# A change to a kernel

A Trainium2 kernel in raw Bass. Each change is traced through the code before it is run; then its result is given, and at the end why.

## The inputs

From the reference program:

~~~python
D_MODEL = 1024
BATCH = 1
SEQ = 512
DEPTH = 2
N_A = DEPTH // 2
N_B = DEPTH - N_A
N_META = 16
POOL_WINDOWS = (2, 4, 8, 16)
N_POOL_GROUPS = len(POOL_WINDOWS)
POOL_GROUP_DIM = D_MODEL // N_POOL_GROUPS
MAX_WINDOW = max(POOL_WINDOWS)
N_HEADS = 8
QK_NOPE_DIM = 128
QK_ROPE_DIM = 64
V_HEAD_DIM = 128
Q_LORA_RANK = 384
KV_LORA_RANK = 256
ROPE_THETA = 10000.0
ATTN_SCALE = (QK_NOPE_DIM + QK_ROPE_DIM) ** -0.5
Q_BLOCK = 128
N_EXPERT_GROUPS = 4
EXPERTS_PER_GROUP = 8
N_EXPERTS = N_EXPERT_GROUPS * EXPERTS_PER_GROUP
TOP_K_IN_GROUP = 2
D_EXPERT = 256
MOE_GROUP_ROWS = 256
RMS_EPS = 1e-6
NEG_INF = -1e30
RG_WIDTH = D_MODEL // 2
RG_BLOCKS = 8
RG_BLOCK = RG_WIDTH // RG_BLOCKS
CONV_WIDTH = 4
RG_C = 8.0
GLA_HEADS = 4
GLA_VDIM = D_MODEL // 2
GLA_KDIM = GLA_VDIM // 2
GLA_HK = GLA_KDIM // GLA_HEADS
GLA_HV = GLA_VDIM // GLA_HEADS
GLA_LOWRANK = 16
GLA_GATE_TAU = 16.0
GLA_CHUNK = 64
EVEN_IN = 2 * RG_WIDTH + 2 * GLA_KDIM + 2 * GLA_VDIM + GLA_LOWRANK
def setup_inputs(seed=0):
    out = dict(first_inputs(seed))
    for name, value in second_inputs(seed + 1).items():
        if name != "x":
            out[name + "_2"] = value
    return out
def setup_inputs(seed=0):
    import zlib
    import numpy as np
    out = dict(_drawn_inputs(seed))
    spreads = {}
    factors = {'b_norm': 5.401,
     'b_q_norm': 5.091,
     'kv_norm': 3.217,
     'kv_lat_norm': 3.559,
     'router_g_bias': 4.789,
     'ev_conv_b_2': 3.733,
     'ev_rg_ba_2': 64.0,
     'ev_rg_bx_2': 35.915,
     'ev_gla_w_up_2': 3.919,
     'ev_gla_b_up_2': 8.0,
     'ev_gla_norm_g_2': 6.846,
     'od_b_f_2': 38.208,
     'od_q_norm_g_2': 8.0,
     'od_k_norm_g_2': 8.0,
     'mlp_b1_2': 4.284,
     'mlp_b2_2': 2.949}
    for name, (base, spread) in spreads.items():
        noise = np.random.default_rng([zlib.crc32(name.encode()), seed]).standard_normal(out[name].shape)
        drawn = base * np.exp(spread * noise) if base else spread * noise
        out[name] = __import__('jax').numpy.asarray(drawn.astype(out[name].dtype))
    for name, factor in factors.items():
        out[name] = (out[name] * factor).astype(out[name].dtype)
    return out
~~~

## The kernel

This version passes the check below. Parts that the changes do not touch are left out, as marked.

~~~python
import concourse.bass as bass
from concourse import mybir
from contextlib import ExitStack
F32 = mybir.dt.float32
F32R = mybir.dt.float32r
I32 = mybir.dt.int32
ALU = mybir.AluOpType
ACT = mybir.ActivationFunctionType
AX = mybir.AxisListType
P = 128
D = 1024
DK = D // P
SEQ, META = 512, 16
XT = SEQ // P
KEYS = SEQ + META
# ... lines 16 to 18 left out
HALF = 512
# ... lines 20 to 26 left out
HEADS, NOPE, ROPE, VD = 8, 128, 64, 128
QR, KVR = 384, 256
MLA_SCALE = (NOPE + ROPE) ** -0.5
# ... lines 30 to 35 left out
    def step(self, *label, by=1):
        self.n += by
        if label:
            self.mark(*label)
        return self.sem, by
# ... lines 41 to 56 left out
        self.A, self.V, self.T, self.G, self.S = (
            self.counter(n) for n in ("scalar_done", "vector_done", "tensor_done", "gpsimd_done", "sync_done"))
# ... lines 59 to 62 left out
    def after(self, *label, i=None, lag=0):
        if label not in self.marks:
            assert not self.marks.get("complete"), label
            return self.A.sem, 1
        key, n, loop = self.marks[label]
        p = self.counter(key)
        if i is None:
            return p.sem, n
        k = self.marks.get(loop, 0)
        return p.sem, n - lag * k + i * k
    def at(self, name, shape, offset, dtype=F32):
        size = 4
        for s in shape[1:]:
            size *= s
        assert offset % 32 == 0 and offset + size <= self.nc.sbuf_usable_end, (name, offset, size)
        self.end = offset + (size + 31) // 32 * 32
        return self.nc.alloc_sbuf_tensor_at(name, shape, dtype, offset=offset)
# ... lines 80 to 103 left out
def const(k, name, rows=P):
    at, w = _C[name]
    return k.CONST[0:rows, at:at + w]
def param(k, name, i=0, n=None, rows=P):
    at, w = _R[name]
# ... lines 109 to 111 left out
def flat(k, a, b, rows=P):
    return k.PS[0:rows, :, :].rearrange("p a b -> p (a b)")[:, a:b]
# ... lines 114 to 158 left out
def norm_scalar(k, act, name, tiles, mode):
# ... lines 160 to 166 left out
    for t in tiles if mode else []:
        c0, w = tile_col(t)
        for half in range(2):
# ... lines 170 to 173 left out
            if mode == "pair":
                act.activation(k.XH[:, rows, c0:c0 + w], src[:, :, 0:w], ACT.Copy).then_inc(
                    *k.A.step(name, "hi", t, half))
            elif mode == "pool":
                c0, w = (2 * META + t * P, P) if t < XT else (META, META)
                act.activation(k.XP[:, rows, c0:c0 + w], src[:, :, 0:w], ACT.Copy).then_inc(
                    *k.A.step(name, "out", t, half))
            else:
                if t >= 2:
                    act.wait_ge(*k.after(name, "logits", t - 2))
                act.activation(k.XF[:, t % 2, rows, :], src, ACT.Copy).then_inc(*k.A.step(name, "out", t, half))
def norm_vector(k, dve, name, tiles, mode, gain):
# ... lines 186 to 190 left out
    def lows(t):
        c0, w = tile_col(t)
        for half in range(2):
# ... lines 194 to 196 left out
            dve.wait_ge(*k.after(name, "hi", t, half))
            dve.tensor_tensor(k.XL[:, rows, c0:c0 + w], src[:, :, 0:w], k.XH[:, rows, c0:c0 + w].bitcast(F32),
                              ALU.subtract).then_inc(*k.V.step(name, "out", t, half))
    for t in tiles:
        if t >= 2:
            dve.wait_ge(*k.after(name, "turned", t - 2, 1))
# ... lines 203 to 211 left out
def norm_tensor(k, pe, name, tiles):
    for t in tiles:
        pe.wait_ge(*k.after(name, "xn", t))
        for half in range(2):
# ... lines 216 to 221 left out
            mm.then_inc(*k.T.step(name, "turned", t, half))
# ... lines 223 to 227 left out
def pool_gpsimd(k, pool):
    load_counts(k, pool)
    pool.memset(k.XP[:, :, 0:META], 0.0).then_inc(*k.G.step())
    pool.memset(k.PA[:, :, :], 0.0).then_inc(*k.G.step())
    pool.memset(k.PB[:, :, :], 0.0).then_inc(*k.G.step("pads"))
def pool_scalar(k, act):
    norm_scalar(k, act, "pool", range(XT + 1), "pool")
    split_high(k, act, LOOK)
    for g in range(4):
        act.wait_ge(*k.after("pooled", g))
        act.activation(k.XH[:, 2 * g:2 * g + 2, 0:SEQ], k.PL[:, :, META:KEYS], ACT.Copy).then_inc(*k.A.step())
        act.activation(k.XH[:, 2 * g:2 * g + 2, SEQ:KEYS], k.PL[:, :, 0:META], ACT.Copy).then_inc(
            *k.A.step("pool hi", g))
def pool_vector(k, dve):
# ... lines 242 to 246 left out
    for g in range(4):
# ... lines 248 to 250 left out
        for level in range(g + 1):
# ... lines 252 to 254 left out
            dve.tensor_tensor(nxt[:, :, META:META + KEYS], cur[:, :, META:META + KEYS],
                              cur[:, :, META - d:META - d + KEYS], ALU.add).then_inc(*k.V.step())
# ... lines 257 to 259 left out
        dve.tensor_tensor(out[:, :, META:META + KEYS], cur[:, :, META:META + KEYS],
                          k.RC[:, g:g + 1, :].to_broadcast([P, 2, KEYS]), ALU.mult).then_inc(*k.V.step())
        dve.wait_ge(*k.V.now())
        if g:
            dve.wait_ge(*k.after("pool hi", g - 1))
# ... lines 265 to 267 left out
        dve.wait_ge(*k.after("pool hi", g))
# ... lines 269 to 273 left out
    for t in range(XT + 1):
        n = tile_col(t)[1]
        for half in range(2):
# ... lines 277 to 283 left out
            dve.tensor_tensor(k.H[0:n, t, cols], k.H[0:n, t, cols], k.TMP[0:n, 0, :], ALU.add).then_inc(*k.V.step())
# ... lines 285 to 309 left out
        mm = pe.matmul(k.PS[:, 4, t * w:(t + 1) * w], k.XF[:, t % 2, j, :], k.WR[:, j, :], start=(j == 0), stop=(j == DK - 1))
# ... lines 311 to 318 left out
        mm = pe.matmul(out, const(k, "upper"), k.PICK[:, t, :], start=(t == 0), stop=True)
    for t in range(T):
        mm = pe.matmul(k.PS[:, 6, 0:NE], const(k, "ones"), k.PICK[:, t, :], start=(t == 0), stop=(t == T - 1))
    mm.then_inc(*k.T.step("ranked", L))
def route_scalar(k, act, L, T):
    norm_scalar(k, act, f"route{L}", range(T), "router")
    act.wait_ge(*k.after("group logits", L))
    act.activation(k.EG[:, 0:T, :], k.DG[:, 0:T, :], ACT.Exp).then_inc(*k.A.step("group exp", L))
    act.wait_ge(*k.after("gap", L))
    act.activation(k.E2[:, 0:T], k.GAP[:, 0:T], ACT.Exp).then_inc(*k.A.step("gap exp", L))
# ... lines 329 to 336 left out
def route_vector(k, dve, L, T):
# ... lines 338 to 340 left out
    V = k.V
# ... lines 342 to 345 left out
    at, _ = _R["rbias"]
    bias = k.PARAM[:, at + L * w:at + (L + 1) * w].unsqueeze(1).to_broadcast([P, T, w])
    dve.tensor_tensor(lg, k.PS[:, 4, 0:T * w].rearrange("p (t w) -> p t w", t=T), bias, ALU.add).then_inc(*V.step())
# ... lines 349 to 357 left out
    at, _ = _C["rev"]
# ... lines 359 to 366 left out
    for n, hit in enumerate((k.HIT1[:, 0:T, :], k.HIT2[:, 0:T, :])):
        top = k.RM[:, 2 + n, 0:T]
        dve.wait_ge(*V.now())
        dve.tensor_reduce(top, le, AX.X, ALU.max).then_inc(*V.step())
        dve.wait_ge(*V.now())
        dve.tensor_tensor(hit, le, bc(top, NE), ALU.is_equal).then_inc(*V.step())
# ... lines 373 to 378 left out
    at, _ = _C["valid"]
# ... lines 380 to 392 left out
    cnt, nb, end = k.CNT[:, 0, :], k.CNT[:, 1, :], k.CNT[:, 2, :]
# ... lines 394 to 400 left out
    dve.tensor_tensor_scan(end, const(k, "ones")[:, 0:NE], nb, 0.0, ALU.mult, ALU.add).then_inc(*V.step())
# ... lines 402 to 417 left out
    at, _ = _C["absent"]
# ... lines 419 to 425 left out
    at, _ = _C["blocks"]
# ... lines 427 to 480 left out
def loop_high(k, act, c0, q, i):
# ... lines 482 to 487 left out
    act.activation(k.WH[s % SPLIT_SLOTS][:, :], k.RAW[(c0 + q) % RAW_SLOTS][:, :], ACT.Copy).then_inc(*k.A.step("high", c0 + q))
def loop_low(k, dve, c0, q, i):
# ... lines 490 to 493 left out
    dve.wait_ge(*k.after("high", c0 + q, i=i, lag=0))
# ... lines 495 to 499 left out
def loop_pair(k, pe, c0, q, i):
    lag = 1 if q < LOOK else 0
    pe.wait_ge(*k.after("high", c0 + q, i=i, lag=lag))
# ... lines 503 to 505 left out
def moe_tensor(k, pe, L, c0):
    s0 = k.SPLIT_NO[c0]
    T = k.T
    pe.wait_ge(*k.after("moe prologue high", L))
    pe.wait_ge(*k.after("moe prologue low", L))
    with pe.Fori(0, NBLK // BODY) as i:
        T.enter(i)
        def turn(j):
            pe.wait_ge(*k.after("gathered", L, j, i=i, lag=0 if j else 1))
            pe.wait_ge(*k.after("moe x lo", L, (j - 1) % BODY, i=i, lag=0 if j else 1))
            for f in range(DK):
                mm = pe.transpose(flat(k, f * P, f * P + P), k.XG[:, j % 2, f * P:(f + 1) * P], const(k, "ident"))
                if f == 3:
                    mm.then_inc(*T.step("moe turned", L, j, 0))
            mm.then_inc(*T.step("moe turned", L, j, 1))
        for j in range(BODY):
# ... lines 522 to 540 left out
            mm.then_inc(*T.step("hidden turned", L, j))
# ... lines 542 to 554 left out
def moe_scalar(k, act, L, c0):
    A = k.A
    split_high(k, act, c0 - 1)
    act.wait_ge(*k.after("used", k.SPLIT_NO[c0] - 1))
    for q in range(LOOK):
        act.wait_ge(*k.after("raw", c0 + q, i=0))
        s = (k.SPLIT_NO[c0] + q) % SPLIT_SLOTS
        act.activation(k.WH[s][:, :], k.RAW[(c0 + q) % RAW_SLOTS][:, :], ACT.Copy).then_inc(*A.step("moe prologue high", L))
    with act.Fori(0, NBLK // BODY) as i:
        A.enter(i)
        def x_high(j):
            for half in range(2):
                act.wait_ge(*k.after("moe turned", L, j, half, i=i))
                act.wait_ge(*k.after("gate up", L, (j - 1) % BODY, i=i, lag=0 if j else 1))
                act.activation(k.XGH[:, 4 * half:4 * half + 4, :].rearrange("p a b -> p (a b)"), k.PS[:, half, :],
                               ACT.Copy).then_inc(*A.step("moe x hi", L, j, half))
        x_high(0)
        for j in range(BODY):
# ... lines 573 to 580 left out
            act.wait_ge(*k.after("hidden turned", L, j, i=i))
            act.wait_ge(*k.after("down", L, (j - 1) % BODY, **prev))
            act.activation(k.HTH[:, :, :].rearrange("p a b -> p (a b)"), k.PS[:, 3, 0:DE], ACT.Copy).then_inc(
# ... lines 584 to 587 left out
            act.activation(k.YB[:, j % 2, 0:HALF], k.PS[:, 4, :], ACT.Copy).then_inc(*A.step("moe y", L, j, 0))
# ... lines 589 to 592 left out
def moe_vector(k, dve, L, c0):
    V = k.V
    split_low(k, dve, c0 - 1)
    dve.wait_ge(*k.after("moe prologue high", L))
# ... lines 597 to 602 left out
    with dve.Fori(0, NBLK // BODY) as i:
        V.enter(i)
        def x_low(j):
            for half in range(2):
                dve.wait_ge(*k.after("moe x hi", L, j, half, i=i))
# ... lines 608 to 611 left out
        for j in range(BODY):
# ... lines 613 to 616 left out
            dve.wait_ge(*k.after("hidden turned", L, (j - 1) % BODY, **prev))
# ... lines 618 to 620 left out
            dve.wait_ge(*k.after("hidden hi", L, j, i=i))
# ... lines 622 to 627 left out
            dve.tensor_copy(k.YB[:, j % 2, HALF:D], k.PS[:, 5, :]).then_inc(*V.step("moe y", L, j, 1))
# ... lines 629 to 636 left out
def moe_gpsimd(k, pool, L, c0):
# ... lines 638 to 653 left out
    if L == 0:
        for n, p in enumerate(xg[1:] + ys):
            pool.dma_start(k.PRIME[:, n, :], k.dram["const"][:, 0:8]).then_inc(*p.step(by=16))
    gather(0, 0)
    with pool.Fori(0, NBLK // BODY) as i:
        for p in xg + ys + [G]:
            p.enter(i)
        for j in range(BODY):
            pool.wait_ge(*k.after("moe turned", L, (j - 1) % BODY, 1, i=i, lag=0 if j else 1))
# ... lines 663 to 691 left out
def high(k, act, dst, src, *label):
    act.activation(dst, src, ACT.Copy).then_inc(*k.A.step(*label))
def low(k, dve, dst, src, hi, *label):
    dve.tensor_tensor(dst, src, hi.bitcast(F32), ALU.subtract).then_inc(*k.V.step(*label))
# ... lines 696 to 713 left out
    at, _ = _C[name]
    h = ROPE // 2
    return k.CONST[:, at + t0 * h:at + (t0 + nt) * h].rearrange("p (t f) -> p t f", t=nt)
def latent_tensor(k, pe, *_):
# ... lines 718 to 734 left out
    pe.wait_ge(*k.after("c normed"))
    pe.wait_ge(*k.after("k turned by position"))
    for t in range(XT + 1):
# ... lines 738 to 744 left out
        pe.transpose(k.PS[:, b, 2 * P:2 * P + n], k.KRD[0:n, t, :], k.CONST[0:n, 0:n]).then_inc(*k.T.step("ck turned", t))
# ... lines 746 to 781 left out
def latent_scalar(k, act, *_):
# ... lines 783 to 786 left out
    for t in range(XT + 1):
        n = tile_col(t)[1]
        act.wait_ge(*k.after("c", t))
        act.activation(k.CB[0:n, t, :], k.PS[0:n, 4 + t % 4, 0:CWID], ACT.Copy).then_inc(*k.A.step("c copied", t))
# ... lines 791 to 794 left out
    act.activation(k.RT[:, 0:XT + 1], k.SS[:, 0:XT + 1], ACT.Sqrt, scale=1.0 / KVR, bias=const(k, "eps")).then_inc(
        *k.A.step("c root"))
    split_high(k, act, c + 3)
    for t in range(XT + 1):
        c0, n = tile_col(t)
        act.wait_ge(*k.after("ck turned", t))
        src = k.PS[:, t % 4, 0:2 * P].rearrange("p (a c) -> p a c", a=2)[:, :, 0:n]
        high(k, act, k.CKH[:, :, c0:c0 + n], src, "ck hi", t)
        act.activation(k.KR[:, c0:c0 + n], k.PS[:, t % 4, 2 * P:2 * P + n], ACT.Copy).then_inc(*k.A.step("kr", t))
    for r in range(2 * HEADS + 2 * (XT + 1)):
        if r == 2 * HEADS:
            split_high(k, act, c + 3 + LOOK)
        if r % 2 == 0:
            dst, src = kv_place(k, r)
            act.wait_ge(*k.after("kv", r))
            act.activation(dst, src, ACT.Copy).then_inc(*k.A.step("kv out", r))
def latent_vector(k, dve, *_):
# ... lines 812 to 814 left out
    for t in range(XT + 1):
        dve.wait_ge(*k.after("latent", "turned", t, 1))
# ... lines 817 to 821 left out
    for t in range(XT + 1):
        dve.scalar_tensor_tensor(out=k.CN[:, t, :], in0=k.CB[:, t, 0:KVR], scalar=k.RS[:, t:t + 1], in1=param(k, "kvrow"),
                                 op0=ALU.mult, op1=ALU.mult).then_inc(*k.V.step("c normed"))
# ... lines 825 to 827 left out
    dve.tensor_copy(k.KRD[:, :, ROPE:P], k.KRD[:, :, 0:ROPE]).then_inc(*k.V.step("k turned by position"))
# ... lines 829 to 841 left out
def query_tensor(k, pe, *_):
# ... lines 843 to 856 left out
    for t in range(XT):
        pe.wait_ge(*k.after("cq normed", t))
        for f in range(3):
            mm = pe.transpose(k.PS[:, t, f * P:(f + 1) * P], k.CQN[:, t, f * P:(f + 1) * P], const(k, "ident"))
        mm.then_inc(*k.T.step("cq turned", t))
    wh, wl = chunk_pair(k, pe, c + 2)
    for t in range(XT):
        pe.wait_ge(*k.after("cq lo", t))
        for f in range(3):
            w = slice(f * HALF, f * HALF + HALF)
# ... lines 867 to 870 left out
    for t in range(XT):
        pe.wait_ge(*k.after("qr rotated", t))
        for f in range(4):
            mm = pe.transpose(k.PS[:, t, f * P:(f + 1) * P], k.QRB[:, t % 2, f * P:(f + 1) * P], const(k, "ident"))
        mm.then_inc(*k.T.step("qr turned", t))
# ... lines 876 to 887 left out
def query_scalar(k, act, *_):
# ... lines 889 to 896 left out
    act.activation(k.RT[:, 0:XT], k.SS[:, 0:XT], ACT.Sqrt, scale=1.0 / QR, bias=const(k, "eps")).then_inc(*k.A.step("cq root"))
    split_high(k, act, c + 3)
    for t in range(XT):
        act.wait_ge(*k.after("cq turned", t))
        high(k, act, k.CQH[:, :, t * P:(t + 1) * P], k.PS[:, t, 0:QR].rearrange("p (a c) -> p a c", a=3), "cq hi", t)
    for t in range(XT):
        act.wait_ge(*k.after("qr turned", t))
        act.activation(k.QRT[:, :, t * P:(t + 1) * P], k.PS[:, t, :].rearrange("p (a c) -> p a c", a=4), ACT.Copy).then_inc(
            *k.A.step("qr out", t))
    split_high(k, act, c + 4)
    for h in range(HEADS):
# ... lines 908 to 910 left out
        act.activation(k.QN[:, h, :], k.PS[:, 4 + h % 4, :], ACT.Copy).then_inc(*k.A.step("qn out", h))
def query_vector(k, dve, *_):
# ... lines 913 to 919 left out
    for t in range(XT):
        dve.scalar_tensor_tensor(out=k.CQN[:, t, :], in0=k.PS[:, 4 + t, 0:QR], scalar=k.RS[:, t:t + 1], in1=param(k, "qrow"),
                                 op0=ALU.mult, op1=ALU.mult).then_inc(*k.V.step("cq normed", t))
    split_low(k, dve, c + 3)
    for t in range(XT):
        dve.wait_ge(*k.after("cq hi", t))
        cols = slice(t * P, (t + 1) * P)
        low(k, dve, k.CQL[:, :, cols], k.PS[:, t, 0:QR].rearrange("p (a c) -> p a c", a=3), k.CQH[:, :, cols], "cq lo", t)
    for t in range(XT):
        dve.wait_ge(*k.after("qr", t))
        if t >= 2:
            dve.wait_ge(*k.after("qr turned", t - 2))
# ... lines 932 to 939 left out
def mla_span(u):
    h, i = divmod(u, XT)
    a = (2 * (u % 2)) * HALF + HALF - P * (i + 1)
    return h, i, a, P * (i + 1) + META
UNITS = HEADS * XT
def attend_tensor(k, pe, *_):
    def scores(u):
        h, i, a, n = mla_span(u)
        if u >= 2:
            pe.wait_ge(*k.after("prob", u - 2))
        q, keys = slice(i * P, (i + 1) * P), slice(0, (i + 1) * P)
        r = slice(64 * (h % 2), 64 * (h % 2) + 64)
        out = flat(k, a, a + n - META)
        pe.matmul(out, k.QN[:, h, q], k.KT[:, h, keys], start=True, stop=False)
        pe.matmul(out, k.QRT[r, h // 2, q], k.KR[r, keys], start=False, stop=False)
        pe.matmul(flat(k, a + n - META - P, a + n - META), const(k, "ident"), const(k, "future"), start=False, stop=True)
# ... lines 956 to 970 stand in the diff
            pe.wait_ge(*k.after("o lo", u - 2))
# ... lines 972 to 1004 stand in the diff
        h, i, a, n = mla_span(u)
        dve.wait_ge(*k.after("scores", u))
        if u >= 2:
            dve.wait_ge(*k.after("prob", u - 2))
        dve.wait_ge(*V.now())
        dve.tensor_reduce(k.TOP[:, u % 2:u % 2 + 1], flat(k, a, a + n), AX.X, ALU.max).then_inc(*V.step())
# ... lines 1011 to 1033 stand in the diff
            wh, wl = chunk_pair(k, pe, c + 2 * half + q)
            for t in range(XT):
                for f in range(4):
                    w = slice(f * HALF, f * HALF + HALF)
                    mm = products(pe, k.PS[:, 4 * half + t, :], ah[:, 4 * q + f, t * P:(t + 1) * P],
                                  al[:, 4 * q + f, t * P:(t + 1) * P], wh[:, w], wl[:, w],
# ... lines 1040 to 1045 left out
def attout_tensor(k, pe):
    rows_tensor(k, pe, "att rows", k.FIRST[("attout",)], k.OTH, k.OTL)
def attout_scalar(k, act):
    split_high(k, act, k.FIRST[("attout",)] + 3)
def attout_vector(k, dve):
    split_low(k, dve, k.FIRST[("attout",)] + 3)
    for half in range(2):
        for t in range(XT):
            dve.wait_ge(*k.after("att rows", half, t))
            cols = slice(half * HALF, half * HALF + HALF)
            dve.tensor_tensor(k.H[:, t, cols], k.H[:, t, cols], k.PS[:, 4 * half + t, :], ALU.add).then_inc(*k.V.step())
def last_scalar(k, act):
    norm_scalar(k, act, "last", range(XT), None)
def last_vector(k, dve):
# ... lines 1060 to 1063 left out
    for t in range(XT):
        dve.scalar_tensor_tensor(out=k.H[:, t, :], in0=k.H[:, t, :], scalar=k.RS[:, t:t + 1], in1=row(k, "final"),
# ... lines 1066 to 1068 left out
def ada_scalar(k, act, s):
# ... lines 1070 to 1072 left out
    for f in range(DK):
# ... lines 1074 to 1076 left out
        high(k, act, k.XH[:, f, 0:SEQ], k.UT[:, f % 2, :], "u hi", s, f)
def ada_vector(k, dve, s):
# ... lines 1079 to 1082 left out
    for q in range(2 * DK):
        f, half = divmod(q, 2)
# ... lines 1085 to 1097 left out
    at, _ = _R["adab"]
# ... lines 1099 to 1104 left out
    dve.scalar_tensor_tensor(out=g, in0=flat(k, 2 * HALF, 4 * HALF), scalar=1.0, in1=g, op0=ALU.add, op1=ALU.add).then_inc(
        *k.V.step())
    dve.wait_ge(*k.V.now())
    for f in range(DK):
        def u(f):
            dve.wait_ge(*k.after("x turned", s, f))
# ... lines 1111 to 1116 left out
        if f + 1 < DK:
            if f >= 1:
                dve.wait_ge(*k.after("u hi", s, f - 1))
            u(f + 1)
        dve.wait_ge(*k.after("u hi", s, f))
        low(k, dve, k.XL[:, f, 0:SEQ], k.UT[:, f % 2, :], k.XH[:, f, 0:SEQ], "u lo", s, f)
def ada_tensor(k, pe, s):
# ... lines 1124 to 1126 left out
    for m in range(2 * DK):
        pe.matmul(k.PS[:, 0, m:m + 1], k.ACC[:, m * P:(m + 1) * P], const(k, "ones")[:, 0:1], start=True, stop=True)
    for half in range(2):
        mm = pe.matmul(k.PS[:, 2 + half, :], const(k, "ones"), k.ACC[:, 2 * D + half * HALF:2 * D + (half + 1) * HALF],
# ... lines 1131 to 1134 left out
def turn_x(k, pe, s, f):
    if f >= 4:
        pe.wait_ge(*k.after("u", s, f - 4))
    for t in range(XT):
        mm = pe.transpose(k.PS[:, 4 + f % 4, t * P:(t + 1) * P], k.H[:, t, f * P:(f + 1) * P], const(k, "ident"))
    mm.then_inc(*k.T.step("x turned", s, f))
def residual(k, dve, half, t, y, s, n):
    cols = slice(half * HALF, half * HALF + HALF)
# ... lines 1143 to 1146 left out
    dve.scalar_tensor_tensor(out=k.H[:, t, cols], in0=k.H[:, t, cols], scalar=ALPHA, in1=tmp,
                             op0=ALU.mult, op1=ALU.add).then_inc(*k.V.step())
def layernorm_vector(k, dve, s):
    V = k.V
    k.V.mark("row done", f"gate{s}")
    for t in range(XT):
        for half in range(2):
            dve.bn_stats(k.BN[:, t, 6 * half:6 * half + 6], k.H[:, t, half * HALF:(half + 1) * HALF]).then_inc(*V.step())
# ... lines 1155 to 1163 left out
    for t in range(XT):
        dve.tensor_scalar(k.H[:, t, :], k.H[:, t, :], k.MV[:, t, 0:1], k.RS[:, t:t + 1], ALU.subtract, ALU.mult).then_inc(*V.step())
        dve.wait_ge(*V.now())
        dve.tensor_tensor(k.H[:, t, :], k.H[:, t, :], row(k, f"lng{s}"), ALU.mult).then_inc(*V.step())
        dve.wait_ge(*V.now())
        dve.tensor_tensor(k.H[:, t, :], k.H[:, t, :], row(k, f"lnb{s}"), ALU.add).then_inc(*V.step())
    V.mark("row done", f"lng{s}")
    V.mark("row done", f"lnb{s}")
def layernorm_scalar(k, act, s):
    act.wait_ge(*k.after("moments", s))
    act.activation(k.RT[:, 0:XT], k.MV[:, :, 1:2].rearrange("p t o -> p (t o)"), ACT.Sqrt, bias=const(k, "lneps")).then_inc(
# ... lines 1175 to 1202 left out
        mm = products(pe, k.PS[0:16, 0, :], wh[:, w], wl[:, w], k.XH[:, f, 0:SEQ], k.XL[:, f, 0:SEQ], f == 0, f == DK - 1)
    mm.then_inc(*k.T.step("used", k.SPLIT_NO[c + 10]))
    k.T.mark("ev z")
def even_in_scalar(k, act):
    c = k.FIRST[("even_in",)]
    split_high(k, act, c + LOOK)
    for m in range(EVT):
# ... lines 1210 to 1213 left out
        if m < 4:
            dst, f, scale = k.XR[:, m, 3:3 + SEQ], ACT.Copy, 1.0
        elif m < 8:
            dst, f, scale = k.YR[:, m - 4, :], ACT.Gelu_apprx_tanh, 1.0
        elif m < 10:
            dst, f, scale = k.GQ[:, m - 8, :], ACT.Copy, 0.125
        elif m < 12:
            dst, f, scale = k.GK[:, m - 10, :], ACT.Copy, 1.0
        else:
            dst, f, scale = k.GS[:, m - 12, :], ACT.Silu, 1.0
        act.activation(dst, src, f, scale=scale).then_inc(*k.A.step("ev out", m))
    split_high(k, act, c + 10)
    act.wait_ge(*k.after("ev v"))
    for t in range(XT):
        act.activation(k.GV[:, t, :], k.PS[:, 4 + t, :], ACT.Copy).then_inc(*k.A.step())
    act.wait_ge(*k.after("ev z"))
    act.activation(k.ZL[:, :], k.PS[0:16, 0, :], ACT.Copy).then_inc(*k.A.step())
# ... lines 1231 to 1237 left out
    V = k.V
# ... lines 1239 to 1254 left out
def log_sigmoid_scalar(k, act, e, *label):
    act.wait_ge(*k.after(*label, "abs"))
    act.activation(e, e, ACT.Exp, scale=-1.0).then_inc(*k.A.step(*label, "exp"))
def lru_gpsimd(k, pool):
    pool.dma_start(k.H[:, XT, :], k.dram["rg"]).then_inc(*k.counter("rg_loaded").step("rg", by=16))
# ... lines 1260 to 1270 left out
def lru_scalar(k, act):
    A = k.A
    log_sigmoid_scalar(k, act, k.LM[:, 1, :], "lam")
    for m in range(RGT):
# ... lines 1275 to 1279 left out
        act.activation(k.LT[:, 1, :], k.PS[:, 2 * (m % 2), :], ACT.Sigmoid, bias=param(k, "ba", m, 1)).then_inc(*A.step())
        act.activation(k.LT[:, 2, :], k.PS[:, 2 * (m % 2) + 1, :], ACT.Sigmoid, bias=param(k, "bx", m, 1)).then_inc(*A.step("gates out", m))
        act.wait_ge(*A.now())
        act.activation(k.LT[:, 3, :], k.LT[:, 1, :], ACT.Exp, scale=k.LM[:, 0, m:m + 1]).then_inc(*A.step())
        act.activation(k.LT[:, 4, :], k.LT[:, 1, :], ACT.Tanh, scale=k.LM[:, 4, m:m + 1]).then_inc(*A.step("decays", m))
# ... lines 1285 to 1288 left out
def lru_vector(k, dve):
    V = k.V
# ... lines 1291 to 1299 left out
    for m in range(RGT):
        if m:
            dve.wait_ge(*k.after("mix hi", m - 1))
# ... lines 1303 to 1318 left out
        dve.wait_ge(*k.after("mix hi", m))
# ... lines 1320 to 1324 left out
def gla_tensor(k, pe):
    T = k.T
    pe.wait_ge(*k.after("wup"))
    for j in range(2):
        mm = pe.matmul(k.PS[:, j, :], k.WUP[:, j * P:(j + 1) * P], k.ZL[:, :], start=True, stop=True)
        mm.then_inc(*T.step("gate logits", j))
    for j in range(2):
# ... lines 1332 to 1334 left out
        mm.then_inc(*T.step("k end turned", j))
# ... lines 1336 to 1346 left out
    for h in range(GH):
# ... lines 1348 to 1355 left out
        mm.then_inc(*T.step("gla scores", h))
# ... lines 1357 to 1371 left out
        pe.matmul(k.PS[:, 4 + h % 2, :], const(k, "ones"), k.GT[:, h % 2, :], start=True, stop=True).then_inc(
            *T.step("gla sums", h))
def gla_scalar(k, act):
    A = k.A
    x, e, z, q = (k.LT[:, n, :] for n in range(4))
    for j in range(2):
        log_sigmoid_scalar(k, act, e, "gla", j)
        act.wait_ge(*k.after("bcum", j))
        act.activation(q, z, ACT.Exp).then_inc(*A.step("exp b", j))
        act.activation(e, z, ACT.Exp, scale=-1.0).then_inc(*A.step("exp -b", j))
        act.activation(k.DCY[:, j, :], z[:, GCH - 1:SEQ:GCH], ACT.Exp).then_inc(*A.step())
        act.wait_ge(*k.after("b end", j))
        act.activation(x, x, ACT.Exp).then_inc(*A.step("exp end", j))
    for j in range(2):
        act.wait_ge(*k.after("k end turned", j))
        act.activation(k.KET[:, j, :, :].rearrange("p a b -> p (a b)"), k.PS[:, 2 + j, :], ACT.Copy).then_inc(
            *A.step("k end out", j))
    for h in range(GH):
# ... lines 1390 to 1394 left out
        act.activation(k.GT[:, h % 2, :], k.PS[:, 4 + h % 2, :], ACT.Sqrt, scale=1.0 / P, bias=const(k, "eps")).then_inc(
# ... lines 1396 to 1398 left out
def gla_vector(k, dve):
    V = k.V
# ... lines 1401 to 1437 left out
    for h in range(GH):
        dve.wait_ge(*k.after("gla scores", h))
# ... lines 1440 to 1451 left out
        dve.wait_ge(*k.after("mix hi", 4 + h))
# ... lines 1453 to 1497 left out
def mlp_scalar(k, act, s):
    c = k.FIRST[("mlp", s)]
    split_high(k, act, c + LOOK)
    for f4 in range(QT):
        for m in range(QM):
# ... lines 1503 to 1508 left out
            act.activation(k.MT[:, r % 2, :], k.PS[:, r % 4, :], ACT.Relu,
                           bias=param(k, "b1", 32 * (s // 2) + r, 1)).then_inc(*k.A.step("relu", s, r))
# ... lines 1511 to 1517 left out
def mlp_vector(k, dve, s):
# ... lines 1519 to 1521 left out
    for f4 in range(QT):
        for m in range(QM):
# ... lines 1524 to 1529 left out
            dve.wait_ge(*k.after("mlp hi", s, r))
            low(k, dve, k.HL[:, m, :], k.MS[:, r % 2, :], k.HH[:, m, :], "mlp lo", s, r)
        for half in range(2):
            cols = slice(half * HALF, half * HALF + HALF)
# ... lines 1534 to 1549 left out
FH = 16
def fox_in_tensor(k, pe):
    c = k.FIRST[("fox_in",)]
    def sums(m):
# ... lines 1554 to 1556 left out
        pe.matmul(k.PS[:, 4 + m % 2, :], const(k, "pairs"), k.FX[:, m % 2, :], start=True, stop=True).then_inc(
# ... lines 1558 to 1574 left out
        mm = products(pe, k.PS[0:16, 6, :], wh[:, w], wl[:, w], k.XH[:, f, 0:SEQ], k.XL[:, f, 0:SEQ], f == 0, f == DK - 1)
    mm.then_inc(*k.T.step("used", k.SPLIT_NO[c + 8]))
    k.T.mark("fox f")
    for half in range(2):
        for q in range(2):
            wh, wl = chunk_pair(k, pe, c + 9 + 2 * half + q)
            for t in range(XT):
                if q == 0:
                    pe.wait_ge(*(k.after("fox v", 0, t) if half else k.after("fox qk", FT - 4 + t)))
                for f in range(4):
                    w = slice(f * HALF, f * HALF + HALF)
# ... lines 1586 to 1589 left out
def fox_in_scalar(k, act):
    c = k.FIRST[("fox_in",)]
    split_high(k, act, c + LOOK)
    for m in range(FT):
# ... lines 1594 to 1600 left out
        act.activation(k.FX[:, m % 2, :], k.PS[:, 4 + m % 2, :], ACT.Sqrt, scale=1.0 / FOX_HD, bias=const(k, "eps")).then_inc(
# ... lines 1602 to 1605 left out
    for half in range(2):
# ... lines 1607 to 1609 left out
        for t in range(XT):
            act.activation(k.FV[:, t, half * HALF:(half + 1) * HALF], k.PS[:, t, :], ACT.Copy).then_inc(*k.A.step("fox v", half, t))
def fox_in_vector(k, dve):
    V = k.V
# ... lines 1614 to 1639 left out
FUNITS = FH * XT
def fox_tensor(k, pe):
    def scores(u):
        h, i = divmod(u, XT)
        m, r = h // 2, slice(64 * (h % 2), 64 * (h % 2) + 64)
        n = (i + 1) * P
        if u >= 2:
            pe.wait_ge(*k.after("fprob", u - 2))
        out = k.PS[:, u % 2, 0:n]
        pe.matmul(out, k.FQ[r, m, i * P:(i + 1) * P], k.FK[r, m, 0:n], start=True, stop=False)
# ... lines 1650 to 1656 stand in the diff
            pe.wait_ge(*k.after("fpt", u - 2))
# ... lines 1658 to 1675 stand in the diff
        act.wait_ge(*k.after("ftop", u))
        if u >= 2:
            act.wait_ge(*k.after("fprob turned", u - 2))
        act.activation(k.FP[:, u % 2, 0:n], k.PS[:, u % 2, 0:n], ACT.Exp, bias=k.TOP[:, 2 + u % 2:3 + u % 2],
                       accum_out=k.SUM[:, u % 2:u % 2 + 1]).then_inc(*k.A.step("fprob", u))
    prob(0)
    for u in range(FUNITS):
        n = (u % XT + 1) * P
# ... lines 1684 to 1692 stand in the diff
        n = (u % XT + 1) * P
        dve.wait_ge(*k.after("fscores", u))
        if u >= 2:
            dve.wait_ge(*k.after("fprob", u - 2))
        dve.wait_ge(*V.now())
        dve.tensor_reduce(k.TOP[:, u % 2:u % 2 + 1], k.PS[:, u % 2, 0:n], AX.X, ALU.max).then_inc(*V.step())
# ... lines 1699 to 1719 stand in the diff
        wh, wl = chunk_pair(k, pe, c + m // 2)
        if m >= 4:
            pe.wait_ge(*k.after("gate sigmoid", m - 4))
        for f in range(DK):
            w = slice(((m % 2) * DK + f) * P, ((m % 2) * DK + f + 1) * P)
            mm = products(pe, k.PS[:, m % 4, :], wh[:, w], wl[:, w], k.XH[:, f, 0:SEQ], k.XL[:, f, 0:SEQ], f == 0, f == DK - 1)
# ... lines 1726 to 1730 left out
def fox_out_scalar(k, act):
    c = k.FIRST[("fox_out",)]
    split_high(k, act, c + LOOK)
    for m in range(DK):
# ... lines 1735 to 1741 left out
        high(k, act, k.OH[:, m, :], k.FX[:, m % 2, :], "gated hi", m)
    split_high(k, act, c + 7)
def fox_out_vector(k, dve):
    c = k.FIRST[("fox_out",)]
    split_low(k, dve, c + LOOK)
    for m in range(DK):
# ... lines 1748 to 1751 left out
        dve.wait_ge(*k.after("gated hi", m))
# ... lines 1753 to 1758 left out
def place_rest(k, nc, top):
    k.QN = k.at("q_nope", [P, HEADS, SEQ], k.SCR)
    k.KT = k.at("k_nope", [P, HEADS, KEYS], k.end)
    k.VAL = k.at("values", [P, XT, D], k.end)
    k.KR = k.at("k_rope", [P, KEYS], k.end)
# ... lines 1764 to 1767 left out
    k.TRB = k.at("rotate_b", [P, XT + 1, ROPE // 2], k.end)
    k.CKH = k.at("ck_high", [P, 2, KEYS], k.XHAT, F32R)
    k.CKL = k.at("ck_low", [P, 2, KEYS], k.end, F32R)
    k.CQN = k.at("cq_norm", [P, XT, QR], k.SCR)
    k.QRT = k.at("q_rope", [P, HEADS // 2, SEQ], k.XHAT)
    a = k.end
# ... lines 1774 to 1781 stand in the diff
    k.OTL = k.at("o_low", [P, HEADS, SEQ], k.XLAT, F32R)
    k.ACC = k.at("ada_sums", [P, 3 * D], k.SCR)
    k.UT = k.at("u_tile", [P, 2, SEQ], k.end)
    k.XR = k.at("rg_in", [P, RGT, SEQ + 3], k.SCR)
    k.YR = k.at("rg_gate", [P, RGT, SEQ], k.end)
    yr = k.end - RGT * SEQ * 4
# ... lines 1788 to 1801 left out
    k.RESID = k.at("residual_tmp", [P, 2, HALF], k.SCR)
    k.FL = k.at("fox_forget", [16, 2, SEQ], k.SPARE)
    k.HH = k.at("mlp_high", [P, QM, SEQ], k.SCR + 2 * HALF * 4, F32R)
    k.HL = k.at("mlp_low", [P, QM, SEQ], k.end, F32R)
    k.YA = k.at("mlp_y", [P, XT, D], k.end)
    k.MT = k.at("mlp_relu", [P, 2, SEQ], k.SPARE)
    k.MS = k.at("mlp_square", [P, 2, SEQ], k.SCR)
    k.FQ = k.at("fox_q", [P, DK, SEQ], k.SCR)
    fk = k.end
    k.FK = k.at("fox_k", [P, DK, SEQ], fk)
    fv = k.end
    k.FV = k.at("fox_v", [P, XT, D], fv)
# ... lines 1814 to 1820 stand in the diff
          query_scalar, "attend": attend_scalar, "attout": attout_scalar, "last": last_scalar, "ada": ada_scalar,
          "layernorm": layernorm_scalar, "even_in": even_in_scalar, "lru": lru_scalar, "gla": gla_scalar,
          "even_out": even_out_scalar, "mlp": mlp_scalar, "fox_in": fox_in_scalar, "fox": fox_scalar, "fox_out":
          fox_out_scalar}
VECTOR = {"pool": pool_vector, "route": route_vector, "moe": moe_vector, "combine": combine_vector, "latent":
# ... lines 1826 to 1863 left out
def program(nc, ctx, marks, dram, out, stop=None):
# ... lines 1865 to 1881 left out
    k.end = 16512
# ... lines 1883 to 1885 left out
    k.H = k.at("h", [P, XT + 1, D], k.end)
    k.SPARE = k.end - D * 4
    k.CONST = k.at("const", [P, CONSTW], k.end)
# ... lines 1889 to 1893 left out
    k.TOP = k.at("tops", [P, 8], k.end)
# ... lines 1895 to 1897 left out
    k.SCC = k.at("scale", [P, DK], k.end)
# ... lines 1899 to 1905 left out
    k.XH = k.at("x_high", [P, DK, KEYS], k.end, F32R)
    k.XLAT = k.end
    k.XL = k.at("x_low", [P, DK, KEYS], k.end, F32R)
    k.SCR = k.end
    k.PS = ctx.enter_context(nc.psum_tensor("psum", [P, 8, HALF], F32))
    top = nc.sbuf_usable_end // 32 * 32
# ... lines 1912 to 1914 left out
    k.XP = k.at("xp", [P, DK, META + KEYS], a)
    k.PA = k.at("window_a", [P, 2, META + KEYS], k.end)
    k.PB = k.at("window_b", [P, 2, META + KEYS], k.end)
    k.PL = k.at("pooled", [P, 2, KEYS], k.end)
    k.TMPAT = k.end
    k.TMP = k.at("mix_tmp", [P, 1, HALF], k.SCR)
    k.RC = k.at("rcnt", [P, 4, KEYS], k.TMPAT)
# ... lines 1922 to 1972 left out
    def _(sync):
        sync.dma_start(k.CONST[:, :], dram["const"]).then_inc(*k.counter("const_loaded").step("const", by=16))
        sync.dma_start(k.H[:, 0:XT, :], dram["x"].rearrange("(t p) d -> p t d", p=P)).then_inc(
            *k.counter("x_loaded").step("x", by=16))
        sync.wait_ge(*k.after("meta zero"))
        sync.dma_start(k.H[0:META, XT, :], dram["meta"]).then_inc(*k.counter("meta_loaded").step("meta", by=16))
# ... lines 1979 to 1991 left out
        sync.dma_start(out.rearrange("(t p) d -> p t d", p=P), k.H[:, 0:XT, :]).then_inc(
# ... lines 1993 to 1995 left out
    def _(pool):
        pool.memset(k.H[:, XT, :], 0.0).then_inc(*k.G.step("meta zero"))
# ... lines 1998 to 2028 left out
    def _(act):
        act.wait_ge(*k.after("const"))
        act.wait_ge(*k.after("param"))
        act.wait_ge(*k.after("x"))
        act.wait_ge(*k.after("meta"))
        run("scalar", SCALAR, act, k.A)
    @block.vector
    def _(dve):
        dve.wait_ge(*k.after("const"))
        dve.wait_ge(*k.after("param"))
        dve.wait_ge(*k.after("x"))
        dve.wait_ge(*k.after("meta"))
        run("vector", VECTOR, dve, k.V)
    @block.tensor
    def _(pe):
        pe.wait_ge(*k.after("const"))
# ... lines 2045 to 2049 left out
        at, w = _C[name]
# ... lines 2051 to 2079 left out
        at, w = _R[name]
# ... lines 2081 to 2191 left out
~~~

## The check

Each version is built for the chip and then run in the instruction-level simulator with its race detector on. The run must end, and the outputs must be finite and agree with the reference within bounds. A version can fail by a data race, a semaphore race, a deadlock, NaN or inf, wrong values, a read of memory that it has not written, or a refusal by the build. The simulator fills memory that was never written with NaN and refuses most reads of bytes that still belong to an earlier tile.

## Change 1, to the kernel above

~~~diff
--- before.py
+++ after.py
@@ -956,15 +956,17 @@
         out = flat(k, a + n - META, a + n)
         pe.matmul(out, k.QN[:, h, q], k.KT[:, h, SEQ:KEYS], start=True, stop=False)
         pe.matmul(out, k.QRT[r, h // 2, q], k.KR[r, SEQ:KEYS], start=False, stop=True).then_inc(*k.T.step("scores", u))
-    def rest(u):
+    def turn(u):
         h, i, a, n = mla_span(u)
         pe.wait_ge(*k.after("prob normed", u))
         if u >= 1:
             pe.wait_ge(*k.after("pt", u - 1))
             pe.wait_ge(*k.after("pt meta", u - 1))
         for j in range(i + 1):
-            pe.transpose(flat(k, (4 + 0) * HALF + j * P, 4 * HALF + (j + 1) * P), k.PR[:, u % 2, j * P:(j + 1) * P], const(k, "ident"))
-        pe.transpose(k.PS[0:META, 5, 0:P], k.PR[:, u % 2, n - META:n], const(k, "ident")).then_inc(*k.T.step("prob turned", u))
+            pe.transpose(flat(k, (4 + 0) * HALF + j * P, 4 * HALF + (j + 1) * P), k.PR[u % 2][:, j * P:(j + 1) * P], const(k, "ident"))
+        pe.transpose(k.PS[0:META, 5, 0:P], k.PR[u % 2][:, n - META:n], const(k, "ident")).then_inc(*k.T.step("prob turned", u))
+    def values(u):
+        h, i, a, n = mla_span(u)
         pe.wait_ge(*k.after("pt", u))
         pe.wait_ge(*k.after("pt meta", u))
         if u >= 2:
@@ -972,33 +974,42 @@
         v = slice(h * VD, (h + 1) * VD)
         out = k.PS[:, 6 + u % 2, 0:P]
         for j in range(i + 1):
-            pe.matmul(out, k.VAL[:, j, v], k.PT[:, j, :], start=(j == 0), stop=False)
-        pe.matmul(out, k.H[0:META, XT, v], k.PT[0:META, 4, :], start=False, stop=True).then_inc(*k.T.step("o", u))
+            pe.matmul(out, k.VAL[:, j, v], k.PT[u % 2][:, j, :], start=(j == 0), stop=False)
+        pe.matmul(out, k.H[0:META, XT, v], k.PT[u % 2][0:META, XT - 1 + u % 2, :], start=False, stop=True).then_inc(*k.T.step("o", u))
     scores(0)
+    scores(1)
     for u in range(UNITS):
-        if u + 1 < UNITS:
-            scores(u + 1)
-        rest(u)
+        turn(u)
+        if u + 2 < UNITS:
+            scores(u + 2)
+        if u >= 1:
+            values(u - 1)
+    values(UNITS - 1)
 def attend_scalar(k, act, *_):
     def prob(u):
         h, i, a, n = mla_span(u)
         act.wait_ge(*k.after("top", u))
         if u >= 2:
             act.wait_ge(*k.after("prob turned", u - 2))
-        act.activation(k.PR[:, u % 2, 0:n], flat(k, a, a + n), ACT.Exp, scale=MLA_SCALE, bias=k.TOP[:, 2 + u % 2:3 + u % 2],
+        act.activation(k.PR[u % 2][:, 0:n], flat(k, a, a + n), ACT.Exp, scale=MLA_SCALE, bias=k.TOP[:, 2 + u % 2:3 + u % 2],
                        accum_out=k.SUM[:, u % 2:u % 2 + 1]).then_inc(*k.A.step("prob", u))
+    def o_high(u):
+        h, i, a, n = mla_span(u)
+        act.wait_ge(*k.after("o", u))
+        high(k, act, k.OTH[:, h, i * P:(i + 1) * P], k.PS[:, 6 + u % 2, 0:P], "o hi", u)
     prob(0)
     for u in range(UNITS):
         h, i, a, n = mla_span(u)
         if u + 1 < UNITS:
             prob(u + 1)
         act.wait_ge(*k.after("prob turned", u))
+        if u >= 2:
+            act.wait_ge(*k.after("o", u - 2))
+        act.activation(k.PT[u % 2][:, 0:i + 1, :].rearrange("p a b -> p (a b)"), flat(k, 4 * HALF, 4 * HALF + (i + 1) * P),
+                       ACT.Copy).then_inc(*k.A.step("pt", u))
         if u >= 1:
-            act.wait_ge(*k.after("o", u - 1))
-        act.activation(k.PT[:, 0:i + 1, :].rearrange("p a b -> p (a b)"), flat(k, 4 * HALF, 4 * HALF + (i + 1) * P),
-                       ACT.Copy).then_inc(*k.A.step("pt", u))
-        act.wait_ge(*k.after("o", u))
-        high(k, act, k.OTH[:, h, i * P:(i + 1) * P], k.PS[:, 6 + u % 2, 0:P], "o hi", u)
+            o_high(u - 1)
+    o_high(UNITS - 1)
 def attend_vector(k, dve, *_):
     V = k.V
     def top(u):
@@ -1011,23 +1022,33 @@
         dve.wait_ge(*V.now())
         dve.tensor_scalar(k.TOP[:, 2 + u % 2:3 + u % 2], k.TOP[:, u % 2:u % 2 + 1], -MLA_SCALE, None, ALU.mult).then_inc(
             *V.step("top", u))
-    top(0)
-    for u in range(UNITS):
+    def normed(u):
         h, i, a, n = mla_span(u)
-        if u + 1 < UNITS:
-            top(u + 1)
         dve.wait_ge(*k.after("prob", u))
         dve.wait_ge(*V.now())
         dve.reciprocal(k.TOP[:, 4 + u % 2:5 + u % 2], k.SUM[:, u % 2:u % 2 + 1]).then_inc(*V.step())
         dve.wait_ge(*V.now())
-        dve.tensor_scalar(k.PR[:, u % 2, 0:n], k.PR[:, u % 2, 0:n], k.TOP[:, 4 + u % 2:5 + u % 2], None, ALU.mult).then_inc(
+        dve.tensor_scalar(k.PR[u % 2][:, 0:n], k.PR[u % 2][:, 0:n], k.TOP[:, 4 + u % 2:5 + u % 2], None, ALU.mult).then_inc(
             *V.step("prob normed", u))
-        dve.wait_ge(*k.after("prob turned", u))
-        if u >= 1:
-            dve.wait_ge(*k.after("o", u - 1))
-        dve.tensor_copy(k.PT[0:META, 4, :], k.PS[0:META, 5, 0:P]).then_inc(*V.step("pt meta", u))
+    def o_low(u):
+        h, i, a, n = mla_span(u)
         dve.wait_ge(*k.after("o hi", u))
         low(k, dve, k.OTL[:, h, i * P:(i + 1) * P], k.PS[:, 6 + u % 2, 0:P], k.OTH[:, h, i * P:(i + 1) * P], "o lo", u)
+    top(0)
+    normed(0)
+    top(1)
+    for u in range(UNITS):
+        if u + 1 < UNITS:
+            normed(u + 1)
+        dve.wait_ge(*k.after("prob turned", u))
+        if u >= 2:
+            dve.wait_ge(*k.after("o", u - 2))
+        dve.tensor_copy(k.PT[u % 2][0:META, XT - 1 + u % 2, :], k.PS[0:META, 5, 0:P]).then_inc(*V.step("pt meta", u))
+        if u + 2 < UNITS:
+            top(u + 2)
+        if u >= 1:
+            o_low(u - 1)
+    o_low(UNITS - 1)
 def rows_tensor(k, pe, name, c, ah, al):
     for half in range(2):
         for q in range(2):
@@ -1650,7 +1671,7 @@
         pe.matmul(out, const(k, "ident")[0:16, h:h + 1].to_broadcast([16, P]), k.FL[:, 0, 0:n], start=False, stop=False)
         pe.matmul(k.PS[:, u % 2, n - P:n], const(k, "ident"), const(k, "future"), start=False, stop=True).then_inc(
             *k.T.step("fscores", u))
-    def rest(u):
+    def turn(u):
         h, i = divmod(u, XT)
         pe.wait_ge(*k.after("fprob normed", u))
         if u >= 2:
@@ -1658,18 +1679,24 @@
         for j in range(i + 1):
             mm = pe.transpose(k.PS[:, 2 + u % 2, j * P:(j + 1) * P], k.FP[:, u % 2, j * P:(j + 1) * P], const(k, "ident"))
         mm.then_inc(*k.T.step("fprob turned", u))
+    def values(u):
+        h, i = divmod(u, XT)
         pe.wait_ge(*k.after("fpt", u))
         if u >= 2:
             pe.wait_ge(*k.after("fo out", u - 2))
         out = k.PS[64 * (h % 2):64 * (h % 2) + 64, 4 + u % 2, 0:P]
         for j in range(i + 1):
-            mm = pe.matmul(out, k.FV[:, j, h * 64:(h + 1) * 64], k.FPT[:, j * P:(j + 1) * P], start=(j == 0), stop=(j == i))
+            mm = pe.matmul(out, k.FV[:, j, h * 64:(h + 1) * 64], k.FPT[u % 2][:, j * P:(j + 1) * P], start=(j == 0), stop=(j == i))
         mm.then_inc(*k.T.step("fo", u))
     scores(0)
+    scores(1)
     for u in range(FUNITS):
-        if u + 1 < FUNITS:
-            scores(u + 1)
-        rest(u)
+        turn(u)
+        if u + 2 < FUNITS:
+            scores(u + 2)
+        if u >= 1:
+            values(u - 1)
+    values(FUNITS - 1)
 def fox_scalar(k, act):
     def prob(u):
         n = (u % XT + 1) * P
@@ -1684,9 +1711,9 @@
         if u + 1 < FUNITS:
             prob(u + 1)
         act.wait_ge(*k.after("fprob turned", u))
-        if u >= 1:
-            act.wait_ge(*k.after("fo", u - 1))
-        act.activation(k.FPT[:, 0:n], k.PS[:, 2 + u % 2, 0:n], ACT.Copy).then_inc(*k.A.step("fpt", u))
+        if u >= 2:
+            act.wait_ge(*k.after("fo", u - 2))
+        act.activation(k.FPT[u % 2][:, 0:n], k.PS[:, 2 + u % 2, 0:n], ACT.Copy).then_inc(*k.A.step("fpt", u))
 def fox_vector(k, dve):
     V = k.V
     def top(u):
@@ -1699,21 +1726,30 @@
         dve.wait_ge(*V.now())
         dve.tensor_scalar(k.TOP[:, 2 + u % 2:3 + u % 2], k.TOP[:, u % 2:u % 2 + 1], -1.0, None, ALU.mult).then_inc(
             *V.step("ftop", u))
-    top(0)
-    for u in range(FUNITS):
-        h, i = divmod(u, XT)
-        n = (i + 1) * P
-        if u + 1 < FUNITS:
-            top(u + 1)
+    def normed(u):
+        n = (u % XT + 1) * P
         dve.wait_ge(*k.after("fprob", u))
         dve.wait_ge(*V.now())
         dve.reciprocal(k.TOP[:, 4 + u % 2:5 + u % 2], k.SUM[:, u % 2:u % 2 + 1]).then_inc(*V.step())
         dve.wait_ge(*V.now())
         dve.tensor_scalar(k.FP[:, u % 2, 0:n], k.FP[:, u % 2, 0:n], k.TOP[:, 4 + u % 2:5 + u % 2], None, ALU.mult).then_inc(
             *V.step("fprob normed", u))
+    def out(u):
+        h, i = divmod(u, XT)
         r = slice(64 * (h % 2), 64 * (h % 2) + 64)
         dve.wait_ge(*k.after("fo", u))
         dve.tensor_copy(k.FQ[r, h // 2, i * P:(i + 1) * P], k.PS[r, 4 + u % 2, 0:P]).then_inc(*V.step("fo out", u))
+    top(0)
+    normed(0)
+    top(1)
+    for u in range(FUNITS):
+        if u + 1 < FUNITS:
+            normed(u + 1)
+        if u + 2 < FUNITS:
+            top(u + 2)
+        if u >= 1:
+            out(u - 1)
+    out(FUNITS - 1)
 def fox_out_tensor(k, pe):
     c = k.FIRST[("fox_out",)]
     for m in range(DK):
@@ -1774,8 +1810,8 @@
     k.QRB = k.at("q_rope_rows", [P, 2, SEQ], a)
     k.TQA = k.at("rotate_c", [P, HEADS, ROPE // 2], k.end)
     k.TQB = k.at("rotate_d", [P, HEADS, ROPE // 2], k.end)
-    k.PR = k.at("prob", [P, 2, KEYS], a)
-    k.PT = k.at("prob_turned", [P, XT + 1, P], k.end)
+    k.PR = [k.at("prob_even", [P, KEYS - P], a), k.at("prob_odd", [P, KEYS], a + (KEYS - P) * 4)]
+    k.PT = [k.at("prob_turned_even", [P, XT, P], k.end), k.at("prob_turned_odd", [P, XT + 1, P], k.end + XT * P * 4)]
     k.CQH = k.at("cq_high", [P, 3, SEQ], k.XLAT, F32R)
     k.CQL = k.at("cq_low", [P, 3, SEQ], k.end, F32R)
     k.OTH = k.at("o_high", [P, HEADS, SEQ], k.SCR, F32R)
@@ -1814,7 +1850,7 @@
     fx = k.end
     k.FX = k.at("fox_tmp", [P, 2, SEQ], fx)
     k.FP = k.at("fox_prob", [P, 2, SEQ], fx)
-    k.FPT = k.at("fox_prob_turned", [P, SEQ], k.SPARE + SEQ * 4)
+    k.FPT = [k.at("fox_prob_turned_even", [P, SEQ - P], k.end), k.at("fox_prob_turned_odd", [P, SEQ], k.SPARE + SEQ * 4)]
     k.OH = k.at("fox_high", [P, DK, SEQ], fk, F32R)
     k.OL = k.at("fox_low", [P, DK, SEQ], fv, F32R)
 SCALAR = {"pool": pool_scalar, "route": route_scalar, "moe": moe_scalar, "latent": latent_scalar, "query":
~~~

### Trace

1. Hunks in order.
- attend_tensor: `rest` splits into `turn` and `values`; order is scores(0), scores(1), then turn(u), scores(u+2), values(u-1). PR and PT become lists; the meta slot is `XT - 1 + u % 2`. Banks 0-3 hold scores, 4 and 5 turned probabilities, 6 and 7 outputs.
- attend_scalar: waits "o" u-2; `o_high` lags one unit.
- attend_vector: `normed(u+1)`, "pt meta" u, `top(u+2)`, `o_low(u-1)`.
- fox_tensor: the same split; FPT becomes a list.
- fox_scalar: waits "fo" u-2.
- fox_vector: `normed(u+1)`, `top(u+2)`, `out(u-1)`.
- place_rest: new shapes and offsets for PR, PT, FPT.

2. Shapes. XT=4, KEYS=528. UNITS=32 and u%2 equals i%2. Even u has i in {0,2}, so n is at most 3*128+16=400=KEYS-P, the width of PR even. Odd u has n up to 528. PT even has 4 slots: data 0..2, meta slot 3. PT odd has 5 slots: data 0..3, meta slot 4. FPT even is 384 wide and even n is at most 384. All indices stay in range.

3. Offsets. PR even at a, 1600 bytes; PR odd at a+1600, 2112 bytes, so k.end = a+3712. In the PT list the elements are evaluated left to right, and `at` sets `self.end` on each call. PT even sits at a+3712, 2048 bytes, and k.end becomes a+5760. The second offset `k.end + XT * P * 4` reads the updated k.end: a+7808. PT odd covers a+7808 to a+10368. The old end was a+4224+2560 = a+6784. The footprint grows by 3584 bytes, 2048 of them an unused gap. Does it overflow or hit a live tensor?

4. Where a lies. `k.QRT` is at XHAT, 4*512*4 = 8192 bytes, so a = XHAT+8192. The line setting XHAT is left out; by the name and by `k.XLAT = k.end` after XH it is the start of XH, 8*528*4 = 16896 bytes, leaving 8704 bytes before XLAT. PT odd ends at a+10368, which is XLAT+1664. `k.OTL` is at XLAT, [P, 8, 512], head h at byte h*2048. PT odd starts at a+7808; slot 0 is 7808-8320, slot 1 is 8320-8832, slot 2 is 8832-9344, slot 3 is 9344-9856, slot 4 is 9856-10368. OTL head 0 is a+8704 to a+10752, with i=0 at 8704-9216, i=1 at 9216-9728, i=2 at 9728-10240, i=3 at 10240-10752. Without the doubled offset PT odd would end at a+8320, inside the 8704 bytes, which agrees with the trimmed even shapes and supports this reading of XHAT. PT odd overlaps OTL head 0. The assert in `at` checks only alignment and `sbuf_usable_end`, so the build is not stopped by it.

5. Ordering of the overlap, first trips. ACT writes pt(1) into slots 0-1 (up to 8832). DVE writes OTL i=0 in o_low(0), which waits "o hi" 0. ACT issues o_high(0) after pt(1), so pt(1) precedes o_low(0) on ACT's FIFO queue. PE reads PT odd in values(1), after waits "pt" 1, "pt meta" 1 and no "o lo" wait, since `if u >= 2` fails for u=1. DVE order in trip 1: normed(2), pt meta(1), top(3), o_low(0). PE order: trip 1 is turn(1), scores(3), values(0); trip 2 is turn(2), scores(4), values(1).

6. Is values(1) ordered against o_low(0)? turn(2) waits "prob normed" 2, "pt" 1, "pt meta" 1; all these DVE marks precede o_low(0). scores(4) waits "prob" 2 on ACT; prob(2) is issued in ACT trip 1 before pt(1) and waits "top" 2, from DVE trip 0. No PE wait before values(1) covers o_low(0). In the other direction o_low(0) waits only "o hi" 0, which follows "o" 0, earlier than values(1). So the DVE write `low(k, dve, k.OTL[:, h, i * P:(i + 1) * P], ...)` to a+8704..9216 and the PE read `k.PT[u % 2][:, j, :]` for j=1 (a+8320..8832) share 128 bytes per partition with nothing between them. That is an unordered write and read on SBUF.

7. Consequences beyond the race. If o_low(0) lands first, values(1) reads low-part values as probabilities for keys 96-127 of block 1. Later pt(3) writes slots 0-3 over OTL head 0, i=0, 1 and part of 2, and every odd unit through u=31 repeats it. attout then reads `k.OTL` head 0 holding probabilities of size up to 1 instead of small residues, so values would be wrong as well. A read of bytes owned by another tensor could also be refused at values(1), if ownership is tracked across these hand-placed tensors; PR and QRB already alias at a, with each written under its own name before its read.

8. MLA deadlock check. PE turn(0) needs normed(0), from prob(0), from top(0), from scores(0). DVE trip 0: normed(1) needs prob(1), which ACT issues in trip 0 and needs top(1), already issued. top(u+2) waits scores(u+2), which follows turn(u) and waits "prob" u. ACT prob(u+1) needs top(u+1) from DVE trip u-1. o_high(u-1) needs values(u-1), which waits "o lo" u-3, issued in DVE trip u-2. The chain advances through u=31.

9. MLA other hazards. Banks 4 and 5: turn(u) waits pt and pt meta u-1. PT parity reuse: both writers wait "o" u-2. Bank 6+u%2: values(u) waits "o lo" u-2, which follows "o hi". SUM parity: prob(u) waits "prob turned" u-2, which follows normed(u-2). Score banks: scores(u) waits "prob" u-2, and prob follows top. Each closes on a quoted wait.

10. Fox. top(u+2) in DVE trip u waits scores(u+2), after turn(u), which needs normed(u) from trip u-1; no cycle. out(u-1) writes FQ block (h,i) of unit u-1, read only by scores(u-1), long complete through "fo". FPT reuse waits "fo" u-2. FPT even is placed after FP at fx+4096, 1536 bytes; what else is live there is in lines left out. This phase runs after the attend phase in any case.

11. Weighing. The waits are consistent, and no deadlock appears. The fault is the doubled offset of PT odd, which runs 1664 bytes into OTL, resting on XHAT being the start of XH. The first unordered pair is o_low(0) against values(1), with no semaphore in either direction, so it holds on every schedule. Corrupted values would show only at the end. The forecast is a data race in the attend phase, with a foreign-tile read or wrong values as lesser outcomes.

Verdict before the run: it fails with a data race (chance of passing: 7 in 100).

### Result

The version failed with a data race.

~~~text
RaceCondition: Single-core race (core 0)
WRITE(o_low_144) without proper synchronization with prior op READ(prob_turned_odd_140) which is PE instruction #2733, but this WRITE is only synchronized with PE instructions through #2722.
Prior Instruction I-10104 :  PE Matmult out=[dt.float32@psum_set+3584:[[4096, 128], [1, 128]]] in=[dt.float32@prob_turned_odd_140_set+128:[[640, 128], [1, 128]], dt.float32@values_123_set+1024:[[4096, 128], [1, 128]]] start_tensor_calc=False stop_tensor_calc=False tile_size=(128, 128) tile_position=(0, 0) 
Current Instruction I-4754 : DVE TensorTensor wait:S[scalar_done]>=464 out=[dt.float32r@o_low_144_set:[[4096, 128], [1, 128]]] in=[dt.float32@psum_set+3072:[[4096, 128], [1, 128]], dt.float32@o_high_143_set:[[4096, 128], [1, 128]]] op=AluOpType.subtract  update:S[vector_done]++1
~~~

## Trying a fix

Steps 3 to 6 found this. Instruction I-10104 is values(1) reading slot 1 of `prob_turned_odd_140`; I-4754 is o_low(0) writing `o_low_144`, synchronized only through PE #2722, before #2733. The repair must place the odd tile at the already advanced `k.end`.

~~~diff
--- before.py
+++ after.py
@@ -1812,5 +1812,5 @@
     k.TQB = k.at("rotate_d", [P, HEADS, ROPE // 2], k.end)
     k.PR = [k.at("prob_even", [P, KEYS - P], a), k.at("prob_odd", [P, KEYS], a + (KEYS - P) * 4)]
-    k.PT = [k.at("prob_turned_even", [P, XT, P], k.end), k.at("prob_turned_odd", [P, XT + 1, P], k.end + XT * P * 4)]
+    k.PT = [k.at("prob_turned_even", [P, XT, P], k.end), k.at("prob_turned_odd", [P, XT + 1, P], k.end)]
     k.CQH = k.at("cq_high", [P, 3, SEQ], k.XLAT, F32R)
     k.CQL = k.at("cq_low", [P, 3, SEQ], k.end, F32R)
~~~

The odd tile moves to a+5760 and ends at a+8320, below XLAT at a+8704 if XHAT is the start of XH, as is likely. It then touches neither the even tile nor OTL, so the reported pair shares no byte. No count or wait changes. The remaining risk is the new even FPT at fx+4096: 1536 bytes whose neighbours stand in left-out lines and which the first race may have hidden. The parity waits otherwise look complete, so a pass is likely. Chance of passing: 87 in 100.

The patched version passed the check.

The pass confirms that the race is gone and that FPT even's placement, for which the try named left-out neighbours, is accepted; the patched version was not run on a chip. The patch cures the fault, adds no wait and gives up no part of the change. The cause says the repair "must place the odd tile at the already advanced `k.end`"; by the step 4 layout, any 32-byte-aligned start from a+5760 to a+6144 clears both neighbours.

## Why change 1 failed

The deciding rule is the code's: `at` advances `k.end` on every call and asserts alignment and the top of SBUF, never disjointness. Before the change the single `prob_turned` ended at a+6784, clear of XLAT.

A chip would be harmed: by the code, later odd units, the last being u=31, overwrite `o_low` head 0 before attout reads it, on any schedule (not run).

The trace in hindsight. The forecast of a data race was right. Step 3 decided it by seeing that the second offset "reads the updated k.end", and steps 4 to 6 followed it to the pair that raced. Step 7 is false in two details that do not touch the verdict. The turned probabilities hold keys on partitions and queries along the free dimension, so the last 128 bytes of slot 1 are queries 96-127 against all keys of block 1, not keys 96-127. Also, only the units with i=3 repeat the write of slots 0-3; those with i=1 write slots 0-1 and the meta slot. Step 4 inferred the left-out XHAT line from the name; the message settles that the two tensors overlap at slot 1. Step 7's doubt about a foreign-tile refusal is settled only in that the race was reported first; its wrong values were not run. Step 10 left FPT even's neighbours to unprinted lines; the patched version keeps that placement and the new waits of steps 8 to 10, and the simulator accepted them.

To carry over. When one hand-placed SBUF tensor is split into several through a helper that advances a running end, recompute each offset after every call, including calls inside one list expression. Compare the new end in bytes with the start of the next tensor live in the same phase.
